# HGRN2 layer: issue order of the state-update and output matmuls on the tensor engine

A Trainium2 kernel in Tile, reviewed for correctness before it was run.

## The reference

~~~python
import math
import jax
import jax.numpy as jnp
from jax import lax
import numpy as np
D_MODEL = 1024
BATCH = 1
SEQ = 128
DEPTH = 4
DEC_BATCH = 1
DEC_SEQ = 256
PAST_LEN = 128
GRID_W = 64
N_MIXERS = 4
HEAD_DIM = 64
ROPE_THETA = 10000.0
Q_BLOCK = 128
WINDOW = 128
EPS = 1e-6
NEG_INF = -1e30
A_HEADS = D_MODEL // (2 * HEAD_DIM)
A_VDIM = 2 * HEAD_DIM
GQA_HEADS = D_MODEL // HEAD_DIM
GQA_KV_HEADS = GQA_HEADS // 4
GQA_GROUP = GQA_HEADS // GQA_KV_HEADS
D_KDIM = 128
D_HEADS = D_MODEL // D_KDIM
D_VDIM = D_MODEL // D_HEADS
D_FDIM = D_HEADS * D_KDIM
CHUNK = 64
D_FF = -(-8 * D_MODEL // (3 * 256)) * 256
N_LAYERS_A = (DEPTH + 3) // 4
N_LAYERS_B = (DEPTH + 2) // 4
N_LAYERS_C = (DEPTH + 1) // 4
N_LAYERS_D = DEPTH // 4
kernel_name = 'hybrid_diffusion_prefix_trunk_step'
def rms_norm(x, gain):
    xf = x.astype(jnp.float32)
    y = xf * lax.rsqrt(jnp.mean(xf * xf, axis=-1, keepdims=True) + EPS)
    return (y * gain.astype(jnp.float32)).astype(x.dtype)
def modulate(h, shift, scale):
    return h * (1 + scale[:, None]) + shift[:, None]
def axial_rope_tables(n_tokens):
    rows = n_tokens // GRID_W
    row = jnp.repeat(jnp.arange(rows, dtype=jnp.float32), GRID_W)
    col = jnp.tile(jnp.arange(GRID_W, dtype=jnp.float32), rows)
    axis_dim = HEAD_DIM // 2
    inv_freq = ROPE_THETA ** (-jnp.arange(0, axis_dim, 2, dtype=jnp.float32) / axis_dim)
    ang = jnp.stack([row[:, None] * inv_freq, col[:, None] * inv_freq], axis=1)
    return jnp.cos(ang), jnp.sin(ang)
def apply_rope(x, cos, sin):
    b, t, h, dh = x.shape
    xr = x.reshape(b, t, h, 2, 2, dh // 4)
    x1, x2 = xr[..., 0, :], xr[..., 1, :]
    cs = cos[None, :, None].astype(x.dtype)
    sn = sin[None, :, None].astype(x.dtype)
    out = jnp.stack([x1 * cs - x2 * sn, x2 * cs + x1 * sn], axis=-2)
    return out.reshape(b, t, h, dh)
def sweep_query_blocks(fn, q):
    b, t = q.shape[:2]
    nb = t // Q_BLOCK
    qb = jnp.moveaxis(q.reshape((b, nb, Q_BLOCK) + q.shape[2:]), 1, 0)
    out = lax.map(lambda a: fn(a[0], a[1]), (qb, jnp.arange(nb)))
    return jnp.moveaxis(out, 0, 1).reshape((b, t) + out.shape[3:])
def gqa_scores(qb, k):
    return jnp.einsum('bqgrd,bsgd->bgrqs', qb, k).astype(jnp.float32) * (HEAD_DIM ** -0.5)
def gqa_values(p, v):
    return jnp.einsum('bgrqs,bsgd->bqgrd', p.astype(v.dtype), v)
def softmax_with_sink(s, sink):
    sk = jnp.broadcast_to(sink[None, :, :, None, None], s.shape[:-1] + (1,))
    return jax.nn.softmax(jnp.concatenate([sk, s], axis=-1), axis=-1)[..., 1:]
def dense_gqa(q, k, v, sink):
    def block(qb, _):
        s = gqa_scores(qb, k)
        p = jax.nn.softmax(s, axis=-1) if sink is None else softmax_with_sink(s, sink)
        return gqa_values(p, v)
    return sweep_query_blocks(block, q)
def project_gqa(h, w_qkv, q_gain, k_gain, rope):
    b, t, _ = h.shape
    q, k, v = jnp.split(h @ w_qkv, [GQA_HEADS * HEAD_DIM, (GQA_HEADS + GQA_KV_HEADS) * HEAD_DIM], axis=-1)
    q = rms_norm(q.reshape(b, t, GQA_HEADS, HEAD_DIM), q_gain)
    k = rms_norm(k.reshape(b, t, GQA_KV_HEADS, HEAD_DIM), k_gain)
    v = v.reshape(b, t, GQA_KV_HEADS, HEAD_DIM)
    if rope is not None:
        q = apply_rope(q, *rope)
        k = apply_rope(k, *rope)
    return q.reshape(b, t, GQA_KV_HEADS, GQA_GROUP, HEAD_DIM), k, v
def mixer_diff_attn(h, w_qkv, w_o, q_gain, k_gain, sub_gain, lam, lam_init, rope, ctx_k, ctx_v):
    b, t, _ = h.shape
    q, k, v = jnp.split(h @ w_qkv, [D_MODEL, 2 * D_MODEL], axis=-1)
    q = rms_norm(q.reshape(b, t, 2 * A_HEADS, HEAD_DIM), q_gain)
    k = rms_norm(k.reshape(b, t, 2 * A_HEADS, HEAD_DIM), k_gain)
    v = v.reshape(b, t, A_HEADS, A_VDIM)
    if rope is not None:
        q = apply_rope(q, *rope)
        k = apply_rope(k, *rope)
    keys, vals = (k, v) if ctx_k is None else (jnp.concatenate([ctx_k, k], axis=1), jnp.concatenate([ctx_v, v], axis=1))
    keys = keys.reshape(b, keys.shape[1], A_HEADS, 2, HEAD_DIM)
    qh = q.reshape(b, t, A_HEADS, 2, HEAD_DIM)
    def block(qb, _):
        s = jnp.einsum('bqhmd,bkhmd->bhmqk', qb, keys).astype(jnp.float32) * (HEAD_DIM ** -0.5)
        p = jax.nn.softmax(s, axis=-1)
        a = p[:, :, 0] - lam * p[:, :, 1]
        return jnp.einsum('bhqk,bkhe->bqhe', a.astype(vals.dtype), vals)
    o = sweep_query_blocks(block, qh)
    o = rms_norm(o, sub_gain) * (1.0 - lam_init)
    return o.reshape(b, t, D_MODEL) @ w_o, k, v
def mixer_window_sink(h, w_qkv, w_o, q_gain, k_gain, sink, rope, ctx_k, ctx_v):
    b, t, _ = h.shape
    q, k, v = project_gqa(h, w_qkv, q_gain, k_gain, rope)
    sink = sink.astype(jnp.float32).reshape(GQA_KV_HEADS, GQA_GROUP)
    if ctx_k is None:
        o = dense_gqa(q, k, v, sink)
    else:
        n_ctx = ctx_k.shape[1]
        pad = ((0, 0), (Q_BLOCK, Q_BLOCK), (0, 0), (0, 0))
        kp, vp = jnp.pad(k, pad), jnp.pad(v, pad)
        offs = jnp.arange(3 * Q_BLOCK) - Q_BLOCK
        qi = jnp.arange(Q_BLOCK)
        def block(qb, j):
            kb = lax.dynamic_slice_in_dim(kp, j * Q_BLOCK, 3 * Q_BLOCK, axis=1)
            vb = lax.dynamic_slice_in_dim(vp, j * Q_BLOCK, 3 * Q_BLOCK, axis=1)
            qpos = j * Q_BLOCK + qi
            kpos = j * Q_BLOCK + offs
            valid = (jnp.abs(qpos[:, None] - kpos[None, :]) <= WINDOW) & ((kpos >= 0) & (kpos < t))[None, :]
            s_band = jnp.where(valid, gqa_scores(qb, kb), NEG_INF)
            s_ctx = gqa_scores(qb, ctx_k)
            p = softmax_with_sink(jnp.concatenate([s_ctx, s_band], axis=-1), sink)
            return gqa_values(p[..., :n_ctx], ctx_v) + gqa_values(p[..., n_ctx:], vb)
        o = sweep_query_blocks(block, q)
    return o.reshape(b, t, D_MODEL) @ w_o, k, v
def mixer_axial_gqa(h, w_qkv, w_o, q_gain, k_gain, rope, ctx_k, ctx_v):
    b, t, _ = h.shape
    q, k, v = project_gqa(h, w_qkv, q_gain, k_gain, rope)
    keys, vals = (k, v) if ctx_k is None else (jnp.concatenate([ctx_k, k], axis=1), jnp.concatenate([ctx_v, v], axis=1))
    o = dense_gqa(q, keys, vals, None)
    return o.reshape(b, t, D_MODEL) @ w_o, k, v
def chunk_gla(q, k, v, log_f, s0):
    b, t, h, dk = q.shape
    n = t // CHUNK
    rs = lambda a: a.reshape(b, n, CHUNK, h, a.shape[-1]).astype(jnp.float32)
    q, k, v, log_f = rs(q), rs(k), rs(v), rs(log_f)
    cum = jnp.cumsum(log_f, axis=2)
    last = cum[:, :, -1:]
    q_dec = q * jnp.exp(cum)
    k_in = k * jnp.exp(-cum)
    k_out = k * jnp.exp(last - cum)
    mask = jnp.tril(jnp.ones((CHUNK, CHUNK), jnp.float32))
    att = jnp.einsum('bnchk,bnshk->bnhcs', q_dec, k_in) * mask
    o_intra = jnp.einsum('bnhcs,bnshv->bnchv', att, v)
    d_state = jnp.einsum('bnshk,bnshv->bnhkv', k_out, v)
    decay = jnp.exp(last[:, :, 0])
    def step(s, inp):
        dec, ds = inp
        return dec[..., None] * s + ds, s
    s_final, s_prev = lax.scan(step, s0.astype(jnp.float32), (jnp.moveaxis(decay, 1, 0), jnp.moveaxis(d_state, 1, 0)))
    s_prev = jnp.moveaxis(s_prev, 0, 1)
    o_inter = jnp.einsum('bnchk,bnhkv->bnchv', q_dec, s_prev)
    return (o_intra + o_inter).reshape(b, t, h, v.shape[-1]), s_final
def mixer_hgrn2(h, w_in, w_o, g_gain, lb, s0):
    b, t, _ = h.shape
    q, f_fwd, f_bwd, i, g = jnp.split(h @ w_in, [D_FDIM, 2 * D_FDIM, 3 * D_FDIM, 3 * D_FDIM + D_MODEL], axis=-1)
    q = jax.nn.silu(q).reshape(b, t, D_HEADS, D_KDIM)
    v = i.reshape(b, t, D_HEADS, D_VDIM)
    outs, finals = [], []
    for d, f_logit in enumerate((f_fwd, f_bwd)):
        lbd = lb[d].astype(jnp.float32)
        f = lbd + (1.0 - lbd) * jax.nn.sigmoid(f_logit.astype(jnp.float32))
        k = (1.0 - f).reshape(b, t, D_HEADS, D_KDIM)
        log_f = jnp.log(f).reshape(b, t, D_HEADS, D_KDIM)
        qd, vd = q, v
        if d == 1:
            qd, k, vd, log_f = (jnp.flip(a, axis=1) for a in (qd, k, vd, log_f))
        o, s_fin = chunk_gla(qd, k, vd, log_f, s0[:, d])
        if d == 1:
            o = jnp.flip(o, axis=1)
        outs.append(o)
        finals.append(s_fin)
    o = (outs[0] + outs[1]).astype(h.dtype)
    o = rms_norm(o, g_gain) * jax.nn.silu(g.reshape(b, t, D_HEADS, D_VDIM))
    return o.reshape(b, t, D_MODEL) @ w_o, jnp.stack(finals, axis=1)
def swiglu(h, w_gate, w_up, w_down):
    return (jax.nn.silu(h @ w_gate) * (h @ w_up)) @ w_down
def setup_inputs(seed: int = 0) -> dict:
    key = jax.random.key(seed)
    ks = iter(jax.random.split(key, 48))
    def normal(shape, scale):
        return jax.random.normal(next(ks), shape, jnp.float32) * scale
    def gain(shape):
        return 1.0 + normal(shape, 0.05)
    D = D_MODEL
    gqa_in = (GQA_HEADS + 2 * GQA_KV_HEADS) * HEAD_DIM
    return {
        'x_prompt': normal((BATCH, SEQ, D), 1.0),
        'x_sample': normal((DEC_BATCH, DEC_SEQ, D), 1.0),
        'c': normal((DEC_BATCH, D), 1.0),
        'cache_a_k': normal((DEC_BATCH, N_LAYERS_A, PAST_LEN, 2 * A_HEADS, HEAD_DIM), 1.0),
        'cache_a_v': normal((DEC_BATCH, N_LAYERS_A, PAST_LEN, A_HEADS, A_VDIM), 1.0),
        'cache_b_k': normal((DEC_BATCH, N_LAYERS_B, PAST_LEN, GQA_KV_HEADS, HEAD_DIM), 1.0),
        'cache_b_v': normal((DEC_BATCH, N_LAYERS_B, PAST_LEN, GQA_KV_HEADS, HEAD_DIM), 1.0),
        'cache_c_k': normal((DEC_BATCH, N_LAYERS_C, PAST_LEN, GQA_KV_HEADS, HEAD_DIM), 1.0),
        'cache_c_v': normal((DEC_BATCH, N_LAYERS_C, PAST_LEN, GQA_KV_HEADS, HEAD_DIM), 1.0),
        'state_d': normal((DEC_BATCH, N_LAYERS_D, 2, D_HEADS, D_KDIM, D_VDIM), 0.3),
        'c_ctx': normal((D,), 1.0),
        'norm_mix': gain((DEPTH, D)),
        'norm_ffn': gain((DEPTH, D)),
        'w_ada': normal((DEPTH, D, 6 * D), 0.5 * D ** -0.5),
        'b_ada': normal((DEPTH, 6 * D), 0.01),
        'w_ffn_gate': normal((DEPTH, D, D_FF), D ** -0.5),
        'w_ffn_up': normal((DEPTH, D, D_FF), D ** -0.5),
        'w_ffn_down': normal((DEPTH, D_FF, D), D_FF ** -0.5),
        'w_qkv_a': normal((N_LAYERS_A, D, 3 * D), D ** -0.5),
        'w_o_a': normal((N_LAYERS_A, D, D), D ** -0.5),
        'qn_a': gain((N_LAYERS_A, HEAD_DIM)),
        'kn_a': gain((N_LAYERS_A, HEAD_DIM)),
        'subln_a': gain((N_LAYERS_A, A_VDIM)),
        'lam_q1_a': normal((N_LAYERS_A, HEAD_DIM), 0.1),
        'lam_k1_a': normal((N_LAYERS_A, HEAD_DIM), 0.1),
        'lam_q2_a': normal((N_LAYERS_A, HEAD_DIM), 0.1),
        'lam_k2_a': normal((N_LAYERS_A, HEAD_DIM), 0.1),
        'w_qkv_b': normal((N_LAYERS_B, D, gqa_in), D ** -0.5),
        'w_o_b': normal((N_LAYERS_B, D, D), D ** -0.5),
        'qn_b': gain((N_LAYERS_B, HEAD_DIM)),
        'kn_b': gain((N_LAYERS_B, HEAD_DIM)),
        'sink_b': normal((N_LAYERS_B, GQA_HEADS), 0.5),
        'w_qkv_c': normal((N_LAYERS_C, D, gqa_in), D ** -0.5),
        'w_o_c': normal((N_LAYERS_C, D, D), D ** -0.5),
        'qn_c': gain((N_LAYERS_C, HEAD_DIM)),
        'kn_c': gain((N_LAYERS_C, HEAD_DIM)),
        'w_in_d': normal((N_LAYERS_D, D, 3 * D_FDIM + 2 * D), D ** -0.5),
        'w_o_d': normal((N_LAYERS_D, D, D), D ** -0.5),
        'gn_d': gain((N_LAYERS_D, D_VDIM)),
        'lb_logits_d': normal((2, DEPTH, D_FDIM), 0.5),
    }
def reference(x_prompt, x_sample, c, cache_a_k, cache_a_v, cache_b_k, cache_b_v, cache_c_k, cache_c_v,
              state_d, c_ctx, norm_mix, norm_ffn, w_ada, b_ada, w_ffn_gate, w_ffn_up, w_ffn_down,
              w_qkv_a, w_o_a, qn_a, kn_a, subln_a, lam_q1_a, lam_k1_a, lam_q2_a, lam_k2_a,
              w_qkv_b, w_o_b, qn_b, kn_b, sink_b, w_qkv_c, w_o_c, qn_c, kn_c,
              w_in_d, w_o_d, gn_d, lb_logits_d):
    rope = axial_rope_tables(x_sample.shape[1])
    cond_ctx = jax.nn.silu(c_ctx)[None]
    cond_lat = jax.nn.silu(c)
    p_lb = jax.nn.softmax(lb_logits_d.astype(jnp.float32), axis=1)
    lb_all = jnp.cumsum(p_lb, axis=1) - p_lb[:, :1]
    zero_state = jnp.zeros((x_prompt.shape[0], 2, D_HEADS, D_KDIM, D_VDIM), jnp.float32)
    xp, xs = x_prompt, x_sample
    new_a_k, new_a_v, new_b_k, new_b_v, new_c_k, new_c_v, new_d = [], [], [], [], [], [], []
    for li in range(DEPTH):
        kind, j = li % N_MIXERS, li // N_MIXERS
        mod_p = jnp.split(cond_ctx @ w_ada[li] + b_ada[li], 6, axis=-1)
        mod_s = jnp.split(cond_lat @ w_ada[li] + b_ada[li], 6, axis=-1)
        hp = modulate(rms_norm(xp, norm_mix[li]), mod_p[0], mod_p[1])
        hs = modulate(rms_norm(xs, norm_mix[li]), mod_s[0], mod_s[1])
        if kind == 0:
            lam_init = 0.8 - 0.6 * math.exp(-0.3 * li)
            lam = (jnp.exp(jnp.sum(lam_q1_a[j] * lam_k1_a[j])) - jnp.exp(jnp.sum(lam_q2_a[j] * lam_k2_a[j]))
                   + lam_init).astype(jnp.float32)
            op, kc, vc = mixer_diff_attn(hp, w_qkv_a[j], w_o_a[j], qn_a[j], kn_a[j], subln_a[j], lam, lam_init,
                                         None, None, None)
            os_, _, _ = mixer_diff_attn(hs, w_qkv_a[j], w_o_a[j], qn_a[j], kn_a[j], subln_a[j], lam, lam_init,
                                        rope, cache_a_k[:, j], cache_a_v[:, j])
            new_a_k.append(kc)
            new_a_v.append(vc)
        elif kind == 1:
            op, kc, vc = mixer_window_sink(hp, w_qkv_b[j], w_o_b[j], qn_b[j], kn_b[j], sink_b[j], None, None, None)
            os_, _, _ = mixer_window_sink(hs, w_qkv_b[j], w_o_b[j], qn_b[j], kn_b[j], sink_b[j],
                                          rope, cache_b_k[:, j], cache_b_v[:, j])
            new_b_k.append(kc)
            new_b_v.append(vc)
        elif kind == 2:
            op, kc, vc = mixer_axial_gqa(hp, w_qkv_c[j], w_o_c[j], qn_c[j], kn_c[j], None, None, None)
            os_, _, _ = mixer_axial_gqa(hs, w_qkv_c[j], w_o_c[j], qn_c[j], kn_c[j],
                                        rope, cache_c_k[:, j], cache_c_v[:, j])
            new_c_k.append(kc)
            new_c_v.append(vc)
        else:
            op, sc = mixer_hgrn2(hp, w_in_d[j], w_o_d[j], gn_d[j], lb_all[:, li], zero_state)
            os_, _ = mixer_hgrn2(hs, w_in_d[j], w_o_d[j], gn_d[j], lb_all[:, li], state_d[:, j])
            new_d.append(sc)
        xp = xp + mod_p[2][:, None] * op
        xs = xs + mod_s[2][:, None] * os_
        hp = modulate(rms_norm(xp, norm_ffn[li]), mod_p[3], mod_p[4])
        hs = modulate(rms_norm(xs, norm_ffn[li]), mod_s[3], mod_s[4])
        xp = xp + mod_p[5][:, None] * swiglu(hp, w_ffn_gate[li], w_ffn_up[li], w_ffn_down[li])
        xs = xs + mod_s[5][:, None] * swiglu(hs, w_ffn_gate[li], w_ffn_up[li], w_ffn_down[li])
    return (xp, xs, jnp.stack(new_a_k, axis=1), jnp.stack(new_a_v, axis=1), jnp.stack(new_b_k, axis=1),
            jnp.stack(new_b_v, axis=1), jnp.stack(new_c_k, axis=1), jnp.stack(new_c_v, axis=1),
            jnp.stack(new_d, axis=1))
_drawn_inputs = setup_inputs
def setup_inputs(seed=0):
    import zlib
    import numpy as np
    out = dict(_drawn_inputs(seed))
    spreads = {}
    factors = {'cache_b_k': 3.66,
     'cache_b_v': 2.944,
     'cache_c_k': 4.422,
     'cache_c_v': 3.591,
     'state_d': 8.0,
     'qn_a': 8.0,
     'subln_a': 2.782,
     'lam_q1_a': 3.732,
     'lam_k2_a': 8.0,
     'qn_b': 8.0,
     'sink_b': 64.0,
     'qn_c': 8.0,
     'gn_d': 6.036}
    for name, (base, spread) in spreads.items():
        noise = np.random.default_rng([zlib.crc32(name.encode()), seed]).standard_normal(out[name].shape)
        drawn = base * np.exp(spread * noise) if base else spread * noise
        out[name] = jnp.asarray(drawn.astype(out[name].dtype))
    for name, factor in factors.items():
        out[name] = (out[name] * factor).astype(out[name].dtype)
    return out
~~~

## The kernel before

This version passed the check below.

Parts that the change does not touch are left out, as marked.

~~~python
from contextlib import ExitStack, contextmanager, nullcontext
import numpy as np
import concourse.bass as bass
import concourse.tile as tile
from concourse import mybir
from concourse._compat import with_exitstack
F32 = mybir.dt.float32
F32R = mybir.dt.float32r
BF16 = mybir.dt.bfloat16
AF = mybir.ActivationFunctionType
ALU = mybir.AluOpType
AX = mybir.AxisListType
PSUM = bass.MemoryType.PSUM
D = 1024
KC = 8
TOK = 384
NP = 128
DFF = 2816
HALF = 11
EPS = 1e-6
UC = 1024
NX = TOK + 2
LOOKM = (3,3,3,4)
LOOKW = (3,4,4)
LOOKF = (4,4,4,4)
RAW_BUFS = 4
W_BUFS = 5
ADA_BUFS = 3
ADA_GROUPS = (1, 0, 2, 4, 3, 5)
SCALE_PE = (0, 1, 2)
PACE = ((0, 1, 2, 3),) * 3
LIM0 = 42
WARM = 16
DMAQ = "aawaawaacw"
PSCH = (2,2,3,3,4,4,5,5,6,7,8,9,10)
ILN = (0,0,0,0,0,0,1,1)
POPS = 2
IL0 = (0,0,0,0,0,0,1,0)
ADA_PE = ((4, 0), (4, 1), (4, 3), (4, 4), (4, 5), (4, 7), (3, 0), (3, 1), (3, 3), (3, 4), (3, 5), (3, 7))
ADA_QKV = ((0, 0, 1, 0, 0, 0, 1, 0),) * 4
ADA_A = (((0.5,1),),((0.5,1),),((1.6,2),),(),((0.5,1),),((1.6,2),))
HOLD = 7
ADA_PRIO = -100
HCOL = (0, 1024, 2048, 4096)
SPLIT_PRIO = -100
ADL = 2
FIN = ((1, 1.4), (1, 3.05), (2, 1.15), (2, 1.25), (2, 1.4), (2, 1.6))
EV = (4, 6)
GA = (1, 3, 5, 7)
LIMF = 8
LATE = 3
RS = (0,1,2,4)
N7 = 4
PREP = 3
RK = (1.0, 1.1, 1.2, 1.3, 1.5, 2.5, 5.5)
DBANKS = dict(acc=(4, 5, 1, 2, 3), tr=(7, 0, 6))
RMS_AT = 1
ATT_A = (2, 3, 1, 1, 2, 1, 0)
ATT_B = (3, 4, 2, 1, 1, 1, 0)
LN_EXP = "natural_log_exp_and_others"
SILU = "silu_and_others"
SIGM = "sigmoid_and_others"
# ... lines 63 to 118 left out
def ada_list():
    out = []
    for c in range(8):
        out += [(0, 0, c, True), (0, 1, c, c in SCALE_PE)]
    out += [(0, g, c, (g, c) in ADA_PE) for g in ADA_GROUPS[2:] for c in range(8)]
    return out + [(li, g, c, False) for li in (1, 2, 3) for g in ADA_GROUPS for c in range(8)]
@with_exitstack
def trunk(ctx: ExitStack, tc: tile.TileContext, a):
    nc = tc.nc
    V, S, G, T = nc.vector, nc.scalar, nc.gpsimd, nc.tensor
    const = ctx.enter_context(tc.tile_pool(name="const", bufs=1))
    big = ctx.enter_context(tc.tile_pool(name="big", bufs=1))
    wp = ctx.enter_context(tc.tile_pool(name="wp", bufs=W_BUFS))
    wk = ctx.enter_context(tc.tile_pool(name="wk", bufs=5))
    sm = ctx.enter_context(tc.tile_pool(name="sm", bufs=4))
    ada_ctx = ctx.enter_context(ExitStack())
    adap = ada_ctx.enter_context(tc.tile_pool(name="adap", bufs=1))
    pp = ctx.enter_context(tc.tile_pool(name="pp", bufs=1, space=PSUM))
# ... lines 137 to 141 left out
    def bank_at(i):
        return pp.tile([128, 512], F32, name=f"b{i}", tag=f"b{i}")
    def load(name, shape, src, eng=None, pool=const):
        t = pool.tile(shape, F32, name=name, tag=name)
        (eng or nc.sync).dma_start(out=t, in_=src)
        return t
    def work(n=TOK):
        return wk.tile([128, n], F32, name="w", tag="w")
# ... lines 150 to 155 left out
    condT = adap.tile([128, KC, 2], F32, name="condT")
    nc.sync.dma_start(out=condT, in_=a["condT"])
    condP = adap.tile([128, KC, 32], F32, name="condP")
    V.memset(condP, 0.0)
    quarter = adap.tile([128, 2], F32, name="quarter")
    condb = adap.tile([128, 2, D], F32, name="condb")
    x = big.tile([128, KC, TOK], F32, name="x")
# ... lines 163 to 165 left out
    ones = const.tile([128, 128], F32, name="ones")
    V.memset(ones, 1.0)
    eps = const.tile([128, 1], F32, name="eps")
    V.memset(eps, EPS)
    junk = adap.tile([128, UC], BF16, name="junk")
# ... lines 171 to 173 left out
    blocks = block_list()
    n_units = sum(b[4] for b in blocks) // UC
    st = dict(dma=0, split=0, blk=0, col=0, raw={}, hi={}, lo={}, look=3)
    def w_dma():
# ... lines 178 to 181 left out
        t = wp.tile([128, UC], F32, name="raw", tag="raw", bufs=RAW_BUFS)
        nc.sync.dma_start(out=t, in_=a["w"][u])
        st["raw"][u] = t
    def w_hi():
# ... lines 186 to 190 left out
        hi = wp.tile([128, UC], F32R, name="wh", tag="wh")
        S.copy(out=hi, in_=st["raw"][u])
        st["hi"][u] = hi
    def w_lo():
# ... lines 195 to 198 left out
        lo = wp.tile([128, UC], F32R, name="wl", tag="wl")
        with tc.high_priority(offset=SPLIT_PRIO), behind("w"):
            V.tensor_tensor(out=lo, in0=st["raw"].pop(u), in1=st["hi"][u].bitcast(F32), op=ALU.subtract)
        st["lo"][u] = lo
# ... lines 203 to 219 left out
    def mod_tile(li):
        if li not in mods:
            mods[li] = sm.tile([128, 48, 2], F32, name="mod", tag="mod", bufs=2)
        return mods[li]
    dram = ctx.enter_context(tc.tile_pool(name="dram", bufs=1, space=bass.MemoryType.DRAM))
    saved = dram.tile([2, D], F32, name="saved")
    def load_cond(t):
        nc.sync.dma_start(out=t.rearrange("p a b -> p (a b)"), in_=saved.rearrange("a b -> (a b)").partition_broadcast(128))
    def more_ada(pool):
        t = pool.tile([128, 2, D], F32, name="cond3")
        load_cond(t)
        ad.update(pool=pool, cond=t, junk=pool.tile([128, UC], BF16, name="junk3"), load=192)
        while ada_dma():
            pass
    def ada_dma():
        i = ad["dma"]
        early = i < 16 and i % 2 == 0
        if i >= min(len(adas), ad["load"]) or not early and ad["held"] == ADA_BUFS:
            return False
        ad["dma"] += 1
        if early:
            c = adas[i][2]
            t = a0s[c // 4][:, c % 4, :]
        else:
            ad["held"] += 1
            t = ad["pool"].tile([128, D], F32, name="ada", tag="ada", bufs=ADA_BUFS)
        (nc.gpsimd if i >= 16 else nc.sync).dma_start(out=t, in_=a["ada"][i])
        ad["raw"][i] = t
        return True
    def ada_finish(li, g):
        m = mod_of(li, g)
# ... lines 251 to 256 left out
    def ada_parts():
# ... lines 258 to 273 left out
        def product():
# ... lines 275 to 279 left out
            row = wk.tile([128, 128], F32, name="row", tag="row", bufs=1)
# ... lines 281 to 283 left out
        def turn(row):
            t = tbank()
            T.matmul(out=t[:, 0:2], lhsT=row, rhs=quarter, start=True, stop=True)
            V.tensor_copy(out=out, in_=t[:, 0:2])
        def finish():
# ... lines 289 to 295 left out
    def ada_step(n=1):
        for _ in range(n):
            if ad["done"] < min(len(adas), ad["limit"]):
                with tc.high_priority(offset=ADA_PRIO), behind("ada"):
                    for f in ada_parts():
                        f()
    def ada_until(li, g):
        end = max(i for i, e in enumerate(adas) if e[:2] == (li, g)) + 1
        while ad["done"] < end:
            ada_step()
# ... lines 306 to 315 left out
    def mm3(out, lh, ll, rh, rl, start, stop):
        T.matmul(out=out, lhsT=lh, rhs=rh, start=start, stop=False)
        T.matmul(out=out, lhsT=lh, rhs=rl, start=False, stop=False)
        T.matmul(out=out, lhsT=ll, rhs=rh, start=False, stop=stop)
    nrm = {}
    def track(d):
        if d == 0:
            nrm["acc"] = wk.tile([128, TOK], F32, name="sqa", tag="sqa", bufs=1)
# ... lines 324 to 332 left out
    def pair(c, rows, lows):
# ... lines 334 to 360 left out
        def turn():
            t = bank[0][:, 256:260]
            for g in range(n):
                T.matmul(out=t[:, 2 * g:2 * g + 2], lhsT=row[:, g, :], rhs=quarter, start=True, stop=True)
            V.tensor_copy(out=m[:, c:8 * n:8, :], in_=t[:, 0:2 * n].rearrange("p (g j) -> p g j", g=n))
            V.tensor_tensor(out=m[:, c:16:8, :], in0=m[:, c:16:8, :],
# ... lines 367 to 370 left out
    def first_products(att, aside):
        boot = att.tile([128, 2 * D], F32, name="boot", tag="qT")
# ... lines 373 to 377 left out
        hh = big.tile([128, KC, NX], F32R, name="hh", tag="hh")
        sq = big.tile([128, KC, TOK], F32, name="sq", tag="hl")
# ... lines 380 to 386 left out
        for _ in range(WARM):
            T.matmul(out=idle[:, 0:128], lhsT=ones, rhs=ones, start=True, stop=True)
        V.reduce_sum(out=quarter, in_=ident.rearrange("p (j i) -> p i j", i=32)[:, 0:2, :], axis=AX.X)
        ss = tbank()[:, :TOK]
# ... lines 391 to 395 left out
        r = wk.tile([128, TOK], F32, name="rn", tag="rn", bufs=1)
# ... lines 397 to 399 left out
        hl = big.tile([128, KC, NX], F32R, name="hl", tag="hl")
# ... lines 401 to 415 left out
        def products(k, i):
            wh, wl = take("in", 0, k, (2048, 1024)[i], 512, look=0 if k < KC - 1 else None)
            for p, (xs, ws) in enumerate(((hh, wh), (hh, wl), (hl, wh))):
                for t in range(3):
                    T.matmul(out=ps[3 * i + t], lhsT=xs[:, k, t * 128:t * 128 + 128], rhs=ws,
# ... lines 421 to 465 left out
    class Norm:
        def __init__(self, li, g_scale, g_shift, tags):
# ... lines 468 to 470 left out
            self.xh = big.tile([128, KC, NX], F32R, name="xh", tag=tags[0])
            self.xl = big.tile([128, KC, NX], F32R, name="xl", tag=tags[1])
# ... lines 473 to 485 left out
        def rms(self):
            ss = tbank()[:, :TOK]
            T.matmul(out=ss, lhsT=ones, rhs=nrm["acc"], start=True, stop=True)
            self.r = wk.tile([128, TOK], F32, name="rn", tag="rn", bufs=1)
            rsqrt(self.r, ss, 1.0 / D, None, work)
        def make(self, c, hh, hl):
            modulated(c, self.r, self.sc, self.sh, hh, hl)
        def scaled(self, ps):
            b = sm.tile([128, 2], F32, name="bx", tag="bx", bufs=8)
# ... lines 495 to 503 left out
    def proj_slices(li, hh, hl, cols, post, ids, step, pend=(), pops=1):
        pend = list(pend)
        for i, c0 in cols:
            ps = [bank_at(j) for j in ids[i]]
            for k in range(KC):
# ... lines 509 to 513 left out
                for t in range(3):
                    c = slice(t * 128, t * 128 + 128)
                    T.matmul(out=ps[t], lhsT=hh[:, k, c], rhs=wh, start=k == 0, stop=False)
                    T.matmul(out=ps[t], lhsT=hh[:, k, c], rhs=wl, start=False, stop=False)
                for t in range(3):
                    c = slice(t * 128, t * 128 + 128)
                    T.matmul(out=ps[t], lhsT=hl[:, k, c], rhs=wh, start=False, stop=k == KC - 1)
            if i == cols[-1][0]:
                return post(i, ps)
# ... lines 523 to 525 left out
    def early(li, nd, ps, weights, hh, hl, step=0):
        todo = list(range(KC))
        for k in range(KC):
            for f, (wh, wl) in enumerate(weights(k)):
                mm3(ps[f][:, :NX], wh, wl, nd.xh[:, k, :], nd.xl[:, k, :], k == 0, k == KC - 1)
            if k == RMS_AT:
                nd.rms()
            if k >= RMS_AT + 1:
                for _ in range(2):
                    if todo and (hh is not nd.xh or todo[0] < k):
                        nd.make(todo.pop(0), hh, hl)
        return todo
    def w_o(li, oh, ol, late):
        late = list(late)
# ... lines 540 to 564 left out
    def ffn(li, nd, pool):
        hh, hl = (pool.tile([128, KC, NX], F32R, name=n, tag=n) for n in ("fhh", "fhl"))
        gate = mod_of(li, 5)
        for half in range(2):
# ... lines 569 to 576 left out
            fh = big.tile([128, HALF, TOK], F32R, name="fh", tag="fh")
            fl = big.tile([128, HALF, TOK], F32R, name="fl", tag="fl")
# ... lines 579 to 607 left out
            for j in range(rest, HALF):
                ps = [bank() for _ in range(2)]
                for m, name in enumerate(("gate", "up")):
                    for k in range(KC):
                        wh, wl = take(name, li, k, (f0 + j) * 128, 128)
# ... lines 613 to 637 left out
    def attn_layer(li, att, nd):
# ... lines 639 to 643 left out
        if not diff:
            qT = att.tile([128, KC, TOK], F32, name="qT", tag="qT")
        gb = att.tile([128, 4, 64], F32, name="gb", tag="gb")
        rope = att.tile([128, 2, 2, 2, 64], F32, name="rope", tag="rope")
        if diff:
            lamv = att.tile([128, 4, 64], F32, name="lamv", tag="lamv")
            lam = att.tile([128, 4], F32, name="lam", tag="lam")
            neglam = lam[:, 3:4]
            subg = att.tile([128, 1], F32, name="subg", tag="subg")
        if li == 1:
            sink = att.tile([128, 16], F32, name="sink", tag="sink")
            mk = att.tile([128, 3, 128], BF16, name="mk", tag="mk")
        def keys():
            return (big.tile([128, nkc, 512], F32, name="kT", tag="fh"),
                    big.tile([128, 4, vw], F32, name="vt", tag="fl"))
# ... lines 659 to 671 left out
        def load_caches():
            nc.sync.dma_start(out=kT[:, :, 0:128], in_=a["ck" + n])
            nc.sync.dma_start(out=vt[:, 0, :], in_=a["cv" + n])
        def prepare():
            V.tensor_scalar(out=gb[:, 0:2, :], in0=gb[:, 0:2, :], scalar1=0.125, scalar2=None, op0=ALU.mult)
# ... lines 677 to 692 left out
        def tiny():
            return sm.tile([128, 24], F32, name="tn", tag="tn", bufs=4)
        KPOS = (384, 128, 256)
        def post_norm(ps, which, col, nh, tchunk, copied=False):
            w = nh * 64
            xs = {}
            def evac():
                for t in range(3):
                    xh = att.tile([128, 512], F32, name="xh", tag="xh")
                    S.copy(out=xh[:, :w], in_=ps[t][:, :w])
                    xs[t] = ps[t] = xh
            def stats(t):
                if t == 0:
                    xs["ss"] = sm.tile([128, 3, 8], F32, name="ss", tag="ss", bufs=2)
# ... lines 707 to 711 left out
            def norm():
                xs["r"] = sm.tile([128, 24], F32, name="rq", tag="rq", bufs=2)
                rsqrt(xs["r"], xs["ss"].rearrange("p a b -> p (a b)"), 1.0 / 64, None, tiny)
            def scale(t):
                xh = xs[t] if copied else att.tile([128, 512], F32, name="xh", tag="xh")
# ... lines 717 to 761 left out
        VPOS = (3, 1, 2)
        def put_v(ps, c0, o, w):
            def go():
                for t in range(3):
                    S.copy(out=vt[:, VPOS[t], o:o + w], in_=ps[t][:, c0:c0 + w])
                nc.gpsimd.dma_start(out=a["v" + n][:, o:o + w], in_=vt[:, 3, o:o + w])
            return go
        def post(i, ps):
# ... lines 770 to 779 left out
        TORD = (1, 2, 0)
        def stats_of(c):
            if ("st", c) not in state:
                state["st", c] = sm.tile([128, 8, 6], F32, name="ast", tag="ast", bufs=3)
            return state["st", c]
        def scores(i, c, t):
# ... lines 786 to 788 left out
            maps = [bank("s") for _ in range(2)]
            for m, ps in enumerate(maps):
                lo = 64 * m
                T.matmul(out=ps[:, :nk], lhsT=qT[lo:lo + 64, c, t * 128:t * 128 + 128],
                         rhs=kT[lo:lo + 64, kc, k0:k0 + nk], start=True, stop=not masked)
            if masked:
                o = 256 if t == 1 else 128
                for ps in maps:
                    T.matmul(out=ps[:, o:o + 128], lhsT=mk[:, 2, :], rhs=mk[:, t - 1, :], start=False, stop=True)
            state["s", i] = [ps[:, :nk + (li == 1)] for ps in maps]
        def maxima(m, i, c, t):
            j, ps = 2 * t + m, state["s", i][m]
            if li == 1:
                hn, w = c // 4 * 8 + m * 4 + c % 4, ps.shape[1]
                V.tensor_copy(out=ps[:, w - 1:w], in_=sink[:, hn:hn + 1])
            V.tensor_reduce(out=stats_of(c)[:, 0, j:j + 1], in_=ps, op=ALU.max, axis=AX.X, negate=True)
        def exps(i, c, t):
            st_ = stats_of(c)
            state["p", i] = []
            for m, ps in enumerate(state.pop(("s", i))):
                j = 2 * t + m
                w = ps.shape[1]
                p = att.tile([128, TOK + 1], F32, name="p", tag="p")
                S.activation(out=p[:, :w], in_=ps, func=AF.Exp, bias=st_[:, 0, j:j + 1], accum_out=st_[:, 1, j:j + 1])
                state["p", i].append(p[:, :w - (li == 1)])
        def inverse(i, c, t):
            j = slice(2 * t + int(diff), 2 * t + 2)
            V.reciprocal(out=stats_of(c)[:, 2, j], in_=stats_of(c)[:, 1, j])
        def coefficient(i, c, t):
# ... lines 818 to 827 left out
        def turn_p(i, c, t):
            p = state.pop(("p", i))
            w = 128 if t == 0 else TOK
            if diff:
# ... lines 832 to 834 left out
                pt = att.tile([128, TOK], F32, name="pt", tag="pt", bufs=3)
# ... lines 836 to 838 left out
            if t == 0:
# ... lines 840 to 842 left out
                pt = att.tile([128, 256], F32, name="ptp", tag="ptp", bufs=2)
# ... lines 844 to 846 left out
            if t == 1:
                state["pts", c] = [att.tile([128, 3, 256], F32, name="pts", tag="pts", bufs=2) for _ in range(2)]
# ... lines 849 to 855 left out
        def pv(i, c, t):
# ... lines 857 to 860 left out
            if diff:
                kcs = (3,) if t == 0 else (0, 1, 2)
                for j, kc in enumerate(kcs):
                    T.matmul(out=o[:, t * 128:t * 128 + 128], lhsT=pt[:, j * 128:j * 128 + 128],
                             rhs=vt[:, kc, c * 128:c * 128 + 128], start=j == 0, stop=j == len(kcs) - 1)
                return
            if t == 1:
                return
            for kc in (3,) if t == 0 else range(3):
                for m in range(2):
                    g = c // 4 * 2 + m
                    rows, vc = slice(m * 64, m * 64 + 64), slice(g * 64, g * 64 + 64)
                    if t == 0:
                        T.matmul(out=o[rows, 0:128], lhsT=vt[:, 3, vc], rhs=pt[m], start=True, stop=True)
                    else:
                        T.matmul(out=o[rows, 128:384], lhsT=vt[:, kc, vc], rhs=pt[m][:, kc, :],
                                 start=kc == 0, stop=kc == 2)
        def finish(c):
# ... lines 879 to 884 left out
            osb = att.tile([128, TOK], F32, name="osb", tag="osb", bufs=2)
# ... lines 886 to 936 left out
        tl, pl, cl, man, pend_at, n0, r0 = ATT_A if diff else ATT_B
        for i, (c, t) in enumerate(items):
            args = (i, c, t)
            at(i, 0, scores, *args)
# ... lines 941 to 959 left out
            if i % 3 == 2:
# ... lines 961 to 963 left out
                if diff:
                    f = i + pl
                    for step_, (e, r) in enumerate(FIN):
                        at(f + e, r, finish_2, step_, c)
                    at(f + FIN[-1][0] + 1, r0 + 4.5, turn_o, c)
# ... lines 969 to 975 left out
        if diff:
            banks(tr=(6, 7))
            with tc.manual_schedule(engines={mybir.EngineType.PE, mybir.EngineType.DVE}):
                hh, hl, ps = first_products(att, load_small)
            kT, vt = keys()
            qT = att.tile([128, KC, TOK], F32, name="qT", tag="qT")
            def step(i, k):
# ... lines 983 to 992 left out
            ids = ((0, 1, 2), (3, 4, 5), (0, 1, 2), (3, 5, 7))
            pend = proj_slices(li, hh, hl, list(enumerate(slice_cols(li))), post, ids, step, pend)
        else:
            kT, vt = keys()
            with behind("w"):
                load_small()
                load_caches()
# ... lines 1000 to 1005 left out
            def weights(k):
                wh, wl = take("in", li, k, c0, 512)
                return [(wh[:, b * 128:b * 128 + 128], wl[:, b * 128:b * 128 + 128]) for b in range(4)]
            todo = early(li, nd, ps, weights, hh, hl)
            fm = [nd.shifted(p) for p in ps]
            tm = []
# ... lines 1012 to 1016 left out
            def step(i, k):
                if todo:
                    nd.make(todo.pop(0), hh, hl)
                if i == 2 and k == 0:
                    banks(s=(0, 1, 2, 4), o=(3, 5), tr=(6,))
# ... lines 1022 to 1030 left out
            ids = (None, (0, 1, 2), (3, 5, 7))
            pend = proj_slices(li, hh, hl, list(enumerate(rest, 1)), post, ids, step, pend, POPS)
        for key, tag in (("oh", "hh"), ("ol", "hl")):
            out[key] = big.tile([128, KC, TOK], F32R, name=key, tag=tag)
# ... lines 1035 to 1039 left out
        for _ in range(n0):
            pend.pop(0)()
        with tc.manual_schedule(engines={mybir.EngineType.PE, mybir.EngineType.DVE}) if man else nullcontext():
            while place[0] < n_items + 1:
                i = advance()
# ... lines 1045 to 1055 left out
    def hgrn_layer(li, dp, nd):
        st["look"] = LOOKM[3]
        vt = dp.tile([128, 3, D], F32, name="vd", tag="vd")
        lbt = dp.tile([128, 2, 4, 8], F32, name="lbt", tag="lbt")
        nc.sync.dma_start(out=lbt, in_=a["lb"])
        rst = dp.tile([128, 2, TOK], F32, name="rst", tag="rst")
        nc.sync.dma_start(out=rst, in_=a["reset"])
        tri = dp.tile([128, 2, 64], F32, name="tri", tag="tri")
        nc.sync.dma_start(out=tri, in_=a["tri"])
        gn = dp.tile([128, 1], F32, name="gn", tag="gn")
        nc.sync.dma_start(out=gn, in_=a["gn"])
        attm = [dp.tile([128, 3, 128], F32, name=f"attm{d}", tag=f"attm{d}") for d in range(2)]
        for d in range(2):
            G.memset(attm[d], 0.0)
        mx = dp.tile([128, 2, 8], F32, name="mx", tag="mx")
        lb = dp.tile([128, 2, 8], F32, name="lbv", tag="lbv")
        oml = dp.tile([128, 2, 8], F32, name="oml", tag="oml")
# ... lines 1073 to 1089 left out
        def post(i, ps):
            def go(t):
                return lambda: S.copy(out=vt[:, t, i * 512:i * 512 + 512], in_=ps[t])
            return [go(t) for t in range(3)]
        banks(tr=(6,))
        hh, hl = nd.xh, nd.xl
        ps = [bank_at(i) for i in (2, 3, 4, 5)]
        todo = early(li, nd, ps, lambda k: [take("in", li, k, c0, 128) for c0 in HCOL], hh, hl)
        hs = {0: {i: nd.shifted(p) for i, p in enumerate(ps)}}
        ps = None
        def step(i, k):
            if todo:
                nd.make(todo.pop(0), hh, hl)
        ids = ((7, 0, 1), (6, 2, 3))
        for f in proj_slices(li, hh, hl, list(enumerate(slice_cols(li))), post, ids, step):
            f()
        banks(**DBANKS)
        oh = big.tile([128, KC, TOK], F32R, name="oh", tag="fh")
        ol = big.tile([128, KC, TOK], F32R, name="ol", tag="fl")
        def tiny():
            return sm.tile([128, 24], F32, name="tn", tag="tn", bufs=4)
        def tmp(tag, bufs):
            return dp.tile([128, TOK], F32, name=tag, tag=tag, bufs=bufs)
# ... lines 1113 to 1127 left out
            for h in range(8 - LATE, 8):
                gate_sig(h)
                gate_mul(h)
            S.preload_act_table_set(LN_EXP)
        def gates(h):
            q = hs[h]
            qp = q[0]
            qs = tmp("qs", 1)
            S.preload_act_table_set(SIGM)
            S.activation(out=qs, in_=qp, func=AF.Sigmoid)
            f = []
            for d in range(2):
                f.append(tmp(f"f{d}", 1))
                S.activation(out=f[d], in_=q[1 + d], func=AF.Sigmoid)
            if h < 8 - LATE:
                gate_sig(h)
            S.preload_act_table_set(LN_EXP)
            ks = []
            for d in range(2):
                V.tensor_scalar(out=f[d], in0=f[d], scalar1=oml[:, d, h:h + 1], scalar2=lb[:, d, h:h + 1],
                                op0=ALU.mult, op1=ALU.add)
                k = tmp(f"k{d}", 1)
                V.tensor_scalar(out=k, in0=f[d], scalar1=-1.0, scalar2=1.0, op0=ALU.mult, op1=ALU.add)
                ks.append(k)
                S.activation(out=f[d], in_=f[d], func=AF.Ln)
            V.tensor_tensor(out=qs, in0=qp, in1=qs, op=ALU.mult)
            if h < 8 - LATE:
                gate_mul(h)
            for d in range(2):
                cum, ec = tmp("cum", 1), tmp(f"qd{d}", 2)
                if d == 0:
                    V.tensor_tensor_scan(out=cum, data0=rst[:, 0, :], data1=f[d], initial=0.0,
                                         op0=ALU.mult, op1=ALU.add)
                else:
                    V.tensor_tensor_scan(out=cum[:, ::-1], data0=rst[:, 1, ::-1], data1=f[d][:, ::-1], initial=0.0,
                                         op0=ALU.mult, op1=ALU.add)
                e = 63 if d == 0 else 0
                c3 = cum.rearrange("p (c j) -> p c j", j=64)
                S.activation(out=ec, in_=cum, func=AF.Exp)
                V.tensor_tensor(out=f[d].rearrange("p (c j) -> p c j", j=64),
                                in0=c3[:, :, e:e + 1].to_broadcast([128, 6, 64]), in1=c3, op=ALU.subtract)
                S.activation(out=f[d], in_=f[d], func=AF.Exp)
                S.activation(out=cum, in_=cum, func=AF.Exp, scale=-1.0)
                dec = sm.tile([128, 6], F32, name="dec", tag="dec", bufs=4)
                V.tensor_copy(out=dec, in_=ec.rearrange("p (c j) -> p c j", j=64)[:, :, e])
                V.tensor_tensor(out=ec, in0=ec, in1=qs, op=ALU.mult)
                ko, ki = f[d], ks[d]
                V.tensor_tensor(out=ko, in0=f[d], in1=ks[d], op=ALU.mult)
                V.tensor_tensor(out=ki, in0=cum, in1=ks[d], op=ALU.mult)
                q["qd", d], q["ki", d], q["ko", d], q["dec", d] = ec, ki, ko, dec
            s0 = dp.tile([128, 2, 128], F32, name="s0", tag="s0", bufs=2)
            nc.gpsimd.dma_start(out=s0, in_=a["state"][h])
            q["s0"] = s0
        def rec_a(h):
            q = hs[h]
            at_ = tbank()
            for d in range(2):
                for t in range(3):
                    for c in range(2):
                        o = t * 128 + c * 64
                        T.matmul(out=at_[c * 64:c * 64 + 64, d * 192 + t * 64:d * 192 + t * 64 + 64],
                                 lhsT=q["ki", d][:, o:o + 64], rhs=q["qd", d][:, o:o + 64], start=True, stop=True)
            for d in range(2):
                for c in range(2):
                    r = slice(c * 64, c * 64 + 64)
                    V.tensor_tensor(out=attm[d][r, :, c * 64:c * 64 + 64],
                                    in0=at_[r, d * 192:d * 192 + 192].rearrange("p (t j) -> p t j", j=64),
                                    in1=tri[r, d, :].unsqueeze(1).to_broadcast([64, 3, 64]), op=ALU.mult)
                    if d:
                        V.tensor_tensor(out=attm[0][r, :, c * 64:c * 64 + 64], in0=attm[0][r, :, c * 64:c * 64 + 64],
                                        in1=attm[1][r, :, c * 64:c * 64 + 64], op=ALU.add)
            for d in range(2):
                tb = tbank()[:, :TOK]
                for t in range(3):
                    T.transpose(tb[:, t * 128:t * 128 + 128], q["ko", d][:, t * 128:t * 128 + 128], ident)
                kt = tmp(f"kt{d}", 1)
                S.copy(out=kt, in_=tb)
                q["kt", d] = kt
        ORD = ((2, 3, 4, 0, 1), (5, 4, 3, 1, 0))
        def rec_b(h, d):
            q = hs[h]
            if d == 0:
                q["sv"] = dp.tile([128, 2, 5, 128], F32, name="sv", tag="sv", bufs=1)
            sv = q["sv"]
            bk = [tbank() for _ in range(2)]
            at_ = {}
            for c in ORD[d]:
                used = sum(1 for cc in at_ if cc % 2 == c % 2)
                out = at_[c] = bk[c % 2][:, used * 128:used * 128 + 128]
                r = slice((c % 2) * 64, (c % 2) * 64 + 64)
                t = c // 2
                T.matmul(out=out, lhsT=q["kt", d][r, t * 128:t * 128 + 128], rhs=vt[r, t, h * 128:h * 128 + 128],
                         start=True, stop=True)
            prev = q["s0"][:, d, :]
            for j in range(3):
                c = ORD[d][j]
                V.scalar_tensor_tensor(out=sv[:, d, j, :], in0=prev, scalar=q["dec", d][:, c:c + 1],
                                       in1=at_[c], op0=ALU.mult, op1=ALU.add)
                prev = sv[:, d, j, :]
            V.tensor_copy(out=sv[:, d, 3, :], in_=at_[ORD[d][3]])
            c = ORD[d][4]
            V.scalar_tensor_tensor(out=sv[:, d, 4, :], in0=sv[:, d, 3, :], scalar=q["dec", d][:, c:c + 1],
                                   in1=at_[c], op0=ALU.mult, op1=ALU.add)
            if d:
                nc.gpsimd.dma_start(out=a["new_d"][h], in_=sv[:, :, 4, :])
        def rec_c(h):
            q = hs[h]
            o = q["o"] = tbank()
            for t in range(3):
                T.matmul(out=o[:, t * 128:t * 128 + 128], lhsT=attm[0][:, t, :], rhs=vt[:, t, h * 128:h * 128 + 128],
                         start=t == 0, stop=False)
            todo = [[], []]
            for j in range(5):
                for d in range(2):
                    if j == 3:
                        c, s = ORD[d][4], q["sv"][:, d, 3, :]
                    elif j == 4:
                        c, s = (5 if d == 0 else 2), q["sv"][:, d, 2, :]
                    else:
                        c, s = ORD[d][j], q["s0"][:, d, :] if j == 0 else q["sv"][:, d, j - 1, :]
                    todo[c % 2].append((c, s, d))
            todo = [todo[i % 2][i // 2] for i in range(10)]
            for i, (c, s, d) in enumerate(todo):
                r = c % 2 * 64
                T.matmul(out=o[r:r + 64, c // 2 * 128:c // 2 * 128 + 128], lhsT=q["qd", d][:, c * 64:c * 64 + 64],
                         rhs=s, start=False, stop=i >= 8)
        def rec_d(h):
            q = hs[h]
            o = q["o"]
            ss, r = tiny(), tiny()
            sq = work()
            for t in range(3):
                S.activation(out=sq[:, t * 128:t * 128 + 128], in_=o[:, t * 128:t * 128 + 128], func=AF.Square,
                             accum_out=ss[:, t:t + 1])
            rsqrt(r[:, 0:3], ss[:, 0:3], 1.0 / 128, None, lambda: tiny()[:, 0:3])
            on = q["on"] = tmp("on", max(1, LATE))
            V.tensor_tensor(out=on.rearrange("p (t e) -> p t e", e=128),
                            in0=o[:, :TOK].rearrange("p (t e) -> p t e", e=128),
                            in1=r[:, 0:3].unsqueeze(2).to_broadcast([128, 3, 128]), op=ALU.mult)
        def rec_f(h):
            q = hs.pop(h)
            tb = tbank()[:, :TOK]
            for t in range(3):
                T.transpose(tb[:, t * 128:t * 128 + 128], q["on"][:, t * 128:t * 128 + 128], ident)
            r = q["on"]
            V.tensor_tensor(out=r, in0=tb, in1=q["gt"], op=ALU.mult)
            S.copy(out=oh[:, h, :], in_=r)
            V.tensor_tensor(out=ol[:, h, :], in0=r, in1=oh[:, h, :].bitcast(F32), op=ALU.subtract)
        seq = hgrn_order()
        slot = {x: n for n, x in enumerate(seq)}
        plan = {}
        def at(i, f):
            plan.setdefault(i, []).append(f)
        ready = [slot[h, 3 if h < 8 - LATE else 2] for h in range(8)]
        for h in range(8):
            n = ready[h + 1] if h < 7 else ready[7] + N7
            at(n, lambda h=h: rec_a(h))
            at(n + RS[0], lambda h=h: rec_b(h, 0))
            at(n + RS[1], lambda h=h: rec_b(h, 1))
            at(n + RS[2], lambda h=h: rec_c(h))
            at(n + RS[2], lambda h=h: rec_d(h))
            at(n + RS[3] if h < 8 - LATE else max(n + RS[3], len(seq)), lambda h=h: rec_f(h))
        for h in range(8):
            at(ready[h], lambda h=h: gates(h))
        at(slot[7, 3], last_gates)
        for n, (h, i) in enumerate(seq):
            if h:
                proj(h, i)
            for f in plan.pop(n, []):
                f()
        late = []
        for i in sorted(plan):
            late += plan[i]
        return w_o(li, oh, ol, late)
    def body():
        nd = None
        for li in range(4):
            ad["limit"] = (LIM0, 144, 184, 184)[li]
            if li == 3:
                while ad["done"] < ad["load"]:
                    ada_step()
                ada_ctx.close()
            with ExitStack() as es:
                pool = es.enter_context(tc.tile_pool(name=f"mix{li}", bufs=1))
                nd = attn_layer(li, Att(pool), nd) if li < 3 else hgrn_layer(li, pool, nd)
            banks(acc=(2, 3, 4, 5, 0, 1) if li < 3 else (5, 1, 0, 2, 3, 4), tr=(6, 7))
            ad["limit"] = min((li + 2) * 48 - LIMF, ad["load"]) if li < 3 else 192
            st["look"] = LOOKF[li]
            with ExitStack() as es:
                if li == 3:
                    more_ada(es.enter_context(tc.tile_pool(name="ada3", bufs=1)))
                nd = ffn(li, nd, es.enter_context(tc.tile_pool(name=f"ffn{li}", bufs=1)))
    class Att:
        BUFS = dict(xh=3, p=7)
        def __init__(self, pool):
            self.pool = pool
        def tile(self, shape, dt, name, tag, bufs=None):
            return self.pool.tile(shape, dt, name=name, tag=tag, bufs=bufs or self.BUFS.get(tag, 1))
    cosin = const.tile([128, 2, 2, 64], F32, name="cosin")
    a0s = [big.tile([128, 4, D], F32, name="a0s", tag=tag) for tag in ("fh", "fl")]
    with tc.manual_schedule(engines={mybir.EngineType.Activation, mybir.EngineType.SP}):
        body()
def rope_constants():
    tok = np.arange(256)
    row, col = (tok // 64).astype(np.float32), (tok % 64).astype(np.float32)
# ... lines 1333 to 1339 left out
def lay_out(inp):
# ... lines 1341 to 1359 left out
    blocks = block_list()
    total = sum(b[4] for b in blocks)
    pack = np.empty((total // UC, 128, UC), f)
    pos = 0
# ... lines 1364 to 1369 left out
    ada = np.empty((len(entries), 128, 1024), f)
    for n, (li, g, c, pe) in enumerate(entries):
        w = i["w_ada"][li][:, g * 1024 + c * 128:g * 1024 + c * 128 + 128]
        ada[n] = w.reshape(8, 128, 128).transpose(1, 0, 2).reshape(128, 1024) if pe else w.T
# ... lines 1374 to 1404 left out
OUTS = {
# ... lines 1406 to 1408 left out
def kernel(**inputs):
    import concourse.bacc as _bacc
    import concourse.tile as _tile
    from concourse import mybir as _mybir
    from concourse.bass_utils import run_bass_kernel_spmd as _run
    nc = _bacc.Bacc("TRN2", target_bir_lowering=False, num_devices=1)
    data = lay_out(inputs)
    arrays, aps = {}, {}
    for name, v in data.items():
        arrays[f"in_{name}_dram"] = v
        aps[name] = nc.dram_tensor(f"in_{name}_dram", v.shape, _mybir.dt.from_np(v.dtype), kind="ExternalInput").ap()
    for name, shape in OUTS.items():
        aps[name] = nc.dram_tensor(f"out_{name}_dram", shape, F32, kind="ExternalOutput").ap()
    with _tile.TileContext(nc) as tc:
        trunk(tc, aps)
    r = _run(nc, [arrays], core_ids=[0])
# ... lines 1425 to 1434 left out
~~~

## The change

The gated linear recurrence of the last layer computes, per head and direction, five chunk products of K=64 and then gathers the intra-chunk and inter-chunk outputs in one PSUM bank. The new table `SIDE` sets the issue order of the five products so that the two row halves of the PE array mostly alternate and neighbouring matmuls can overlap. Both groups of matmuls are wrapped in `tc.manual_schedule(engines={mybir.EngineType.PE})`, so that the scheduler keeps the written order. The arithmetic, the bank layout and the recurrence order in `ORD` are meant to stay as they were.

~~~diff
--- before.py
+++ after.py
@@ -1203,22 +1203,24 @@
                 kt = tmp(f"kt{d}", 1)
                 S.copy(out=kt, in_=tb)
                 q["kt", d] = kt
         ORD = ((2, 3, 4, 0, 1), (5, 4, 3, 1, 0))
+        SIDE = ((3, 2, 1, 4, 0), (5, 4, 3, 0, 1))
         def rec_b(h, d):
             q = hs[h]
             if d == 0:
                 q["sv"] = dp.tile([128, 2, 5, 128], F32, name="sv", tag="sv", bufs=1)
             sv = q["sv"]
             bk = [tbank() for _ in range(2)]
             at_ = {}
-            for c in ORD[d]:
-                used = sum(1 for cc in at_ if cc % 2 == c % 2)
-                out = at_[c] = bk[c % 2][:, used * 128:used * 128 + 128]
-                r = slice((c % 2) * 64, (c % 2) * 64 + 64)
-                t = c // 2
-                T.matmul(out=out, lhsT=q["kt", d][r, t * 128:t * 128 + 128], rhs=vt[r, t, h * 128:h * 128 + 128],
-                         start=True, stop=True)
+            with tc.manual_schedule(engines={mybir.EngineType.PE}):
+                for c in SIDE[d]:
+                    used = sum(1 for cc in at_ if cc % 2 == c % 2)
+                    out = at_[c] = bk[c % 2][:, used * 128:used * 128 + 128]
+                    r = slice((c % 2) * 64, (c % 2) * 64 + 64)
+                    t = c // 2
+                    T.matmul(out=out, lhsT=q["kt", d][r, t * 128:t * 128 + 128],
+                             rhs=vt[r, t, h * 128:h * 128 + 128], start=True, stop=True)
             prev = q["s0"][:, d, :]
             for j in range(3):
                 c = ORD[d][j]
                 V.scalar_tensor_tensor(out=sv[:, d, j, :], in0=prev, scalar=q["dec", d][:, c:c + 1],
@@ -1232,11 +1234,8 @@
                 nc.gpsimd.dma_start(out=a["new_d"][h], in_=sv[:, :, 4, :])
         def rec_c(h):
             q = hs[h]
             o = q["o"] = tbank()
-            for t in range(3):
-                T.matmul(out=o[:, t * 128:t * 128 + 128], lhsT=attm[0][:, t, :], rhs=vt[:, t, h * 128:h * 128 + 128],
-                         start=t == 0, stop=False)
             todo = [[], []]
             for j in range(5):
                 for d in range(2):
                     if j == 3:
@@ -1246,12 +1245,16 @@
                     else:
                         c, s = ORD[d][j], q["s0"][:, d, :] if j == 0 else q["sv"][:, d, j - 1, :]
                     todo[c % 2].append((c, s, d))
             todo = [todo[i % 2][i // 2] for i in range(10)]
-            for i, (c, s, d) in enumerate(todo):
-                r = c % 2 * 64
-                T.matmul(out=o[r:r + 64, c // 2 * 128:c // 2 * 128 + 128], lhsT=q["qd", d][:, c * 64:c * 64 + 64],
-                         rhs=s, start=False, stop=i >= 8)
+            with tc.manual_schedule(engines={mybir.EngineType.PE}):
+                for t in range(3):
+                    T.matmul(out=o[:, t * 128:t * 128 + 128], lhsT=attm[0][:, t, :],
+                             rhs=vt[:, t, h * 128:h * 128 + 128], start=t == 0, stop=False)
+                for i, (c, s, d) in enumerate(todo):
+                    r = c % 2 * 64
+                    T.matmul(out=o[r:r + 64, c // 2 * 128:c // 2 * 128 + 128],
+                             lhsT=q["qd", d][:, c * 64:c * 64 + 64], rhs=s, start=False, stop=i >= 8)
         def rec_d(h):
             q = hs[h]
             o = q["o"]
             ss, r = tiny(), tiny()
~~~

## The check

The check is the build for the chip, then a run in the instruction-level simulator with its race detector on. The run must end, and the outputs must be finite and agree with the reference within bounds. The ways it can end:

A. it passes
B. a data race: two accesses to the same memory (SBUF, PSUM or DRAM) that nothing orders, a PSUM bank conflict among them
C. a semaphore race: a wait that different increments can meet, or an increment or clear that is not ordered with a wait and can change what the wait sees
D. deadlock or hang: instructions wait on each other for ever, whether the build finds the cycle, the simulator stops, or the run times out
E. NaN or inf turns up in an output or on the way
F. wrong values: finite, but they differ from the reference by more than the check allows
G. a read of memory that was never written or still holds another tile's data, or an access out of bounds
H. the build refuses the kernel: no space, an operand or instruction that the hardware rules do not allow, or a check of the builder such as low-precision accumulation
I. the chip stops the program with an error

## The review, before the run

**Does `SIDE` cover the same chunks as `ORD`?** `ORD[0]` is (2,3,4,0,1) and `SIDE[0]` is (3,2,1,4,0), so both are {0,1,2,3,4}. `ORD[1]` is (5,4,3,1,0) and `SIDE[1]` is (5,4,3,0,1), so both are {0,1,3,4,5}. Every `at_[c]` that the vector code looks up through `ORD` therefore exists.

**Column placement.** A product's column is `used * 128`, where `used` counts earlier chunks of the same parity.
- Direction 0, even: 2,4,0 under both tables. Odd: 3,1 under both.
- Direction 1, odd: 5,3,1 under both. Even: 4,0 under both.

Every product lands at the address it had before. At most three slots of 128 columns fill 384 of the bank's 512 fp32.

**Written-bits in `rec_b`.** Each product has `start=True, stop=True`, and nothing accumulates on it. A later `start` in the bank clears bits, not data, so earlier columns survive, as before.

**Row tiles and banks.** Even chunks use partitions 0–63 and write `bk[0]`. Odd chunks use 64–127 and write `bk[1]`. `DBANKS` gives `tr=(7, 0, 6)`, and successive bank requests rotate, so the two banks differ. The Trainium skill's PSUM page warns about different row tiles writing one bank × quadrant at once. The parity-to-bank mapping avoids that, and the alternation does not weaken it.

**First-write order.** In direction 0, `bk[1]` is now written before `bk[0]`. The two tiles carry different tags (`b{i}`), so no same-tag order is inverted. For its own slot, each write waits only for the bank's previous tile. The bank sequence of one head is `rec_a` 3, `rec_b` 2+2, `rec_c` 1, `rec_f` 1. Each function finishes reading its banks before a later function reuses them, and `rec_d` directly follows `rec_c` in the plan.

**PE writes against DVE reads.** `V.scalar_tensor_tensor(... in1=at_[c] ...)` and `V.tensor_copy(out=sv[:, d, 3, :], in_=at_[ORD[d][3]])` are still traced after all five products. The automatic dependencies per tile and bank still order them. Manual scheduling fixes issue order; existing uses show that it does not remove dependencies.

**`rec_c`.** The three `attm` matmuls moved below the Python code that builds `todo`, but that code emits no instruction. The traced order is unchanged: `t == 0` with `start`, two overwrites onto cleared bits, then ten accumulations ending with `stop=i >= 8`. The last two cover both partition halves. Holding this order on PE can only help the one-`start`-per-bank scheme. The column slices `c // 2 * 128` and rows `c % 2 * 64` are untouched.

**Deadlock from mixing manual and free PE work.** This deserves the least trust.
- Nesting inside the outer `{Activation, SP}` context is already done by `first_products` and the attention loops, with `{PE, DVE}`. There, manual PE instructions also depend on earlier free PE projections.
- The new blocks contain only PE instructions, so nesting cannot change the order of Activation or SP.
- The added edges run forward in program order. Their inputs (`kt`, `vt`, `attm`, `qd`, `s0`, `sv`) all come from earlier code.
- For single-buffered tiles, `rec_b(h, 1)` sits at n+1 and `rec_c(h)` at n+2, both before the next head's `rec_a`. For head 7, `rec_a` sits at `ready[7] + 4`, while head 6 ends its use of `kt` at `ready[7] + 1` and of `sv` at `ready[7] + 2`. `kt` and `sv` therefore never wait on later code.
- The weight split was already in program order on Activation, and the look-ahead stays at four against five `wh` buffers.

Work placed in `late` runs inside `w_o`, whose body is not shown. It is still traced in plan order.

**Numerics and build.** Products, operands and accumulation order are the same. No new tile, dtype or instruction form appears, and `mybir` is in module scope. Uninitialised reads: the off-diagonal blocks of `attm` are still zeroed by `G.memset`.

Chances: A 0.90, B 0.02, C 0.01, D 0.04, E 0.005, F 0.01, G 0.005, H 0.01, I 0.00.

Forecast: A.

## The result

The version passed the check. It also gave the right result on a Trainium2 chip.

## Which parts matter

Each of these was run through the same check:

- the change without its part at lines 1214 to 1220 (from `for c in ORD[d]:`) of the kernel before: passed the check
- the change without its part at lines 1250 to 1253 (from `for i, (c, s, d) in enumerate(todo):`) of the kernel before: read memory that it had not written, or went out of bounds ("RuntimeError: Attempt to read data for psum tensor b0_14211 (id: 622) accessed memory that's potentially conflicting with /   - b0_14073 (line 143, id: 617)")

## Why

**The intra-chunk matmul in `rec_c` must come first on its bank.** Of the thirteen matmuls into `o`, only the `t == 0` one has a true `start`. It writes all 128 partitions, because `attm[0][:, t, :]` has 128 columns. Its start therefore clears the written-bits of the bank over all four quadrants. The `t` = 1 and 2 matmuls then overwrite their clear columns, and the ten with `start=False` add to what is there. The change moves the three below the Python that builds `todo`. That code emits no instruction, so the issue order is still start, two overwrites, ten additions.

**The second run shows that the group needs these three; it did not try a late start.** It removed the new block but kept the deletion of the three `attm` matmuls, as the two places in the diff are read here. What remained was ten matmuls with `start=False` and no start at all. The ten do cover every output block: `todo` holds chunks 0 and 1 once each and 2 to 5 twice each. The fault is thus not an unwritten column. The message names `b0_14211` as conflicting with the earlier tile `b0_14073`, which fits accumulation onto a bank whose bits and bytes belonged to its previous user. It does not say whether a matmul or a later reader raised it. Bank 0 is in `tr=(7, 0, 6)`, which fits `o = q["o"] = tbank()`.

**`rec_b` writes with two row tiles, each to its own bank.** The products contract over 64 partitions, `r = slice((c % 2) * 64, (c % 2) * 64 + 64)`, and go to `bk[c % 2]`. Bank and row half both follow chunk parity, so within one call no order of `SIDE` can put two row tiles on one bank, as long as the two tiles of `bk` are on different banks. Choosing the bank by position in the tuple would have broken this: in (3,2,1,4,0), chunk 0 would share a bank with 3 and 1 (not run).

**Consumers find each product by chunk.** The vector code reads `at_[c]` through `ORD`, and `at_` stores the address with the product. It needs `SIDE[d]` to hold the same set as `ORD[d]`: {0,1,2,3,4} and {0,1,3,4,5}. It does. A missing chunk would fail the lookup while the kernel is built (not run). The columns also happen to be unchanged, since both tables list each parity in the same order.

**In `rec_c` the alternating matmuls use the same bank but different column tiles.** They contract over all 128 partitions and write `o[r:r + 64, ...]`, so neighbours touch disjoint quadrants. Pairs on the same block are additions, whose order changes neither the operands nor the set of terms.

**Fixing the PE order closes no cycle.** Everything the blocks read (`kt`, `vt`, `attm`, `qd`, `s0`, `sv`) is produced earlier in code order. The two tiles of `bk` must sit on different banks. Their products interleave on PE, and a second tile on the first one's only slot would wait for readers traced after both (not run). The passing build agrees that this does not happen; the body of `tbank` is left out.

**What the runs leave open.** The version without the `rec_b` part passed, and so did the kernel before with neither block. The fixed order in `rec_b` is therefore not needed to pass this check. No run kept the three `attm` matmuls while dropping only the manual order in `rec_c` with the new `rec_b`. No timing is shown, so any gain in speed is not settled.

## On a chip

The Trainium skill's PSUM page says that two row tiles writing one bank and quadrant at once can raise a collision or give silently wrong sums, and that a wrong start order gives wrong numbers with no error, so concurrent PE tiles are what a chip run must confirm. That run was made and its result was right. How far it made the tiles overlap is not shown.

## The review in hindsight

The forecast was right. The deciding step was "The traced order is unchanged: `t == 0` with `start`, two overwrites onto cleared bits, then ten accumulations". The run with the new `rec_c` block left out confirms that this group depends on those opening matmuls.

Two steps were looser than they read. "Every product lands at the address it had before" is true but not needed, because readers go through `at_[c]`; set equality and parity-to-bank were the conditions that mattered. "both before the next head's `rec_a`" was counted only for the head 6 to head 7 handover; for the others it rests on the spacing in `hgrn_order`, whose body is left out.

The review also did not say that the alternation in `rec_c` uses column tiles rather than row tiles. That distinction is why sharing one bank is allowed there.

## What to carry to other kernels

When matmuls of one PSUM accumulation group are moved, find the one that carries the start, check that it is still issued first, and check that it covers every partition the later ones add to. Leaving it and the two beside it out here made the check stop on a conflict with the bank's earlier tile, though the ten matmuls left in the code still address every block. When only the issue order of independent products changes, check that the set is the same, that readers look products up by name, and that row tiles still map to separate banks.
